# A change to a kernel

A Trainium2 kernel in raw Bass. Each change is traced through the code before it is run; then its result is given, and at the end why.

## The inputs

From the reference program:

~~~python
D_MODEL = 1024
BATCH = 1
SEQ = 1024
DEPTH = 1
GLA_HEADS = 4
GLA_DK = D_MODEL // 16
GLA_DV = D_MODEL // 8
GLA_RANK = 16
GLA_GATE_NORM = 16.0
ML_HEADS = 4
ML_DK = D_MODEL // 16
ML_DV = D_MODEL // 8
ML_CONV = 4
S5_GROUP = 16
S5_WIDTH = D_MODEL // 2
S5_GROUPS = S5_WIDTH // S5_GROUP
S5_STATE = 64
S5_DT_MIN = 0.001
S5_DT_MAX = 0.1
CHUNK = 64
FFN_HIDDEN = ((8 * D_MODEL + 767) // 768) * 256
N_BRANCH = 3
RMS_EPS = 1e-6
IN_SIZES = (
    GLA_HEADS * GLA_DK,
    GLA_HEADS * GLA_DK,
    GLA_HEADS * GLA_DV,
    GLA_RANK,
    GLA_HEADS * GLA_DV,
    ML_HEADS * ML_DK,
    ML_HEADS * ML_DK,
    ML_HEADS * ML_DV,
    ML_HEADS,
    ML_HEADS,
    ML_HEADS * ML_DV,
    S5_WIDTH,
    N_BRANCH * D_MODEL,
)
IN_DIM = sum(IN_SIZES)
DEPTH_2 = 2
MEM_LEN = 256
HEAD_DIM = 64
N_MIX_HEADS = D_MODEL // HEAD_DIM
N_MEM_HEADS = 4
N_TOK_HEADS = N_MIX_HEADS - N_MEM_HEADS
TOK_WIDTH = N_TOK_HEADS * HEAD_DIM
MEM_WIDTH = N_MEM_HEADS * HEAD_DIM
Q_LORA = 384
def setup_inputs(seed=0):
    out = dict(first_inputs(seed))
    for name, value in second_inputs(seed + 1).items():
        if name != "x":
            out[name + "_2"] = value
    return out
def setup_inputs(seed=0):
    import zlib
    import numpy as np
    out = dict(_drawn_inputs(seed))
    spreads = {}
    factors = {'ml_conv_b': 6.677,
     'ml_i_b': 7.322,
     's5_lam_re': 200.0,
     's5_glu_b': 8.0,
     'branch_gate_b': 8.0,
     'mla_q_norm_2': 8.0,
     'mla_kv_norm_2': 8.0,
     'lru_conv_b_2': 20.096,
     'lru_b_rgate_2': 64.0,
     'lru_b_igate_2': 56.961,
     'ln_g_2': 40.268,
     'ln_b_2': 21.52}
    for name, (base, spread) in spreads.items():
        noise = np.random.default_rng([zlib.crc32(name.encode()), seed]).standard_normal(out[name].shape)
        drawn = base * np.exp(spread * noise) if base else spread * noise
        out[name] = jnp.asarray(drawn.astype(out[name].dtype))
    for name, factor in factors.items():
        out[name] = (out[name] * factor).astype(out[name].dtype)
    return out
~~~

## The kernel

This version passes the check below. Parts that the changes do not touch are left out, as marked.

~~~python
import math
from contextlib import ExitStack
import numpy as np
import concourse.bass as bass
from concourse import mybir
F32 = mybir.dt.float32
F32R = mybir.dt.float32r
I32 = mybir.dt.int32
ACT = mybir.ActivationFunctionType
ALU = mybir.AluOpType
AX = mybir.AxisListType
P = 128
D = 1024
T = 1024
DT = D // P
HALF = 512
CH = T // P
# ... lines 18 to 23 left out
HEADS = 4
DK = 64
# ... lines 26 to 36 left out
VEC = {}
def _columns():
    at = 0
# ... lines 40 to 49 left out
CONST = {}
def _constants():
    at = 0
# ... lines 53 to 60 left out
        self.sem, self.n = sem, 0
class Link:
    def __init__(self, eng, count):
        self.eng, self.count, self.k, self.i, self.per = eng, count, 0, None, 0
    def loop(self, i, per):
        self.i, self.per, self.k = i, per, 0
# ... lines 67 to 73 left out
    def close(self, iters=1):
        if self.i is not None:
            assert self.k == self.per, (self.k, self.per)
        self.count.n += self.k * iters
def build(nc, a):
    ctx = ExitStack()
    with ctx:
        names = {}
        spans = []
        def sb_in(scope, name, shape, dt=F32, high=False):
# ... lines 84 to 97 left out
        def split_in(scope, name, n, cols=T, high=False):
            return tuple(sb_in(scope, f"{name}_{part}", [P, n, cols], F32R, high) for part in ("hi", "lo"))
        def sem(name):
            return Count(ctx.enter_context(nc.semaphore(name)))
        ps = ctx.enter_context(nc.psum_tensor("ps", [P, 8, HALF], F32))
        pair = [ps[:, 2 * p:2 * p + 2, :].rearrange("p a n -> p (a n)") for p in range(4)]
# ... lines 104 to 111 left out
        def V(name, j=0, n=1):
            at = VEC[name][0]
            return vec[:, at + j:at + j + n]
        def C(name, lo=0, hi=None):
            at, n = CONST[name]
            return cst[:, at + lo:at + (n if hi is None else hi)]
        ident, ones = C("ident"), C("ones")
# ... lines 119 to 121 left out
        pe_done = sem("pe_done")
        act_free = sem("act_free")
        dve_free = sem("dve_free")
        ada_full = [sem(f"ada_full{s}") for s in range(ADA_RING)]
        act_own = sem("act_own")
        dve_own = sem("dve_own")
# ... lines 128 to 130 left out
        act_out = sem("act_out")
        dve_out = sem("dve_out")
        pool_out = sem("pool_out")
        pe_s, pe_o, act_p, dve_o = sem("pe_s"), sem("pe_o"), sem("act_p"), sem("dve_o")
# ... lines 135 to 160 left out
        def three(w, x, out, start, stop, cols=None):
# ... lines 162 to 167 left out
        def linear(nm, kt, rhs, plan, emit, own=None, ntok=T, split_to=None, aside=None,
                   aside_act=None):
            ktp = kt
            U = len(plan)
# ... lines 172 to 199 left out
                def _(sp):
                    if iters == 1:
                        feed_raw(sp, None, s0, slots)
                    else:
                        with sp.Fori(0, iters, 1) as i:
                            feed_raw(sp, i, s0, slots)
# ... lines 206 to 270 left out
                def _(act):
                    if aside_act is not None:
                        aside_act(act)
                    evacuate("act", act)
                @block.vector
                def _(dve):
                    if aside is not None:
                        aside(dve)
                    evacuate("dve", dve)
# ... lines 280 to 304 left out
        def token_major(chunks, cols, kt, lhs, dest, aside=None, aside_act=None):
# ... lines 306 to 311 left out
                def _(sp):
                    feed_raw(sp, None, s0, slots)
# ... lines 314 to 340 left out
                def _(dve):
                    if aside is not None:
                        aside(dve)
                    for c in range(1, chunks, 2):
                        dve.wait_ge(pe_done.sem, base + slots - 1 + c + 1)
                        dest(c, nc.vector.tensor_copy, ps[:, c, 0:cols])
                @block.gpsimd
                def _(pool):
                    for sl in range(slots):
                        rest_of_slot(pool, None, s0 + sl + RING, slots)
# ... lines 351 to 355 left out
        def norm(src, n, groups, width, scale, out=None, bias=None, residual=None, gate=None, center=False,
                 split=None, kept=0):
# ... lines 358 to 377 left out
                def spread(g, p):
                    flat = dg[:, g].rearrange("p c j -> p (c j)")
                    for h in range(2):
                        mm = nc.tensor.matmul(pair[p][:, h * HALF:(h + 1) * HALF], ones,
                                              flat[:, h * HALF:(h + 1) * HALF], start=True, stop=True)
                    mm.then_inc(pe_done.sem, 1)
# ... lines 384 to 517 left out
        def split_block(n, src, parts, mul=None, func=None):
# ... lines 519 to 533 left out
                def _(dve):
                    for t in range(n + 2):
                        if t < n and mul is not None:
                            nc.vector.tensor_tensor(src(t), src(t), mul(t), ALU.mult).then_inc(dve_out.sem, 1)
                        if t >= 2 and t % 2 == 0:
                            rest(dve, nc.vector, t - 2)
                @block.gpsimd
                def _(pool):
                    for t in range(1, n, 2):
                        rest(pool, nc.gpsimd, t)
# ... lines 544 to 551 left out
                def _(sp):
                    sp.dma_start(dst, src).then_inc(loaded.sem, 16)
                    loaded.n += 16
                    sp.wait_ge(loaded.sem, loaded.n)
# ... lines 556 to 558 left out
                def _(sp):
                    for count, dst, src in transfers:
                        sp.dma_start(dst, src).then_inc(count.sem, 16)
                        count.n += 16
# ... lines 563 to 565 left out
                def _(sp):
                    sp.wait_ge(count.sem, count.n)
# ... lines 568 to 572 left out
        pick = sb_in(ada_scope, "ada_pick", [P, 4, P])
        act0_wide = sb_in(ada_scope, "ada_silu", [P, DT, P])
        picked = sem("ada_picked")
        base = pe_done.n
# ... lines 577 to 608 left out
            def _(pool):
                for n in range(RING):
                    rest_of_slot(pool, None, n, 0)
# ... lines 612 to 647 left out
        H = split_in(h_scope, "h", DT)
# ... lines 649 to 653 left out
        def by_chunk(parts):
            return lambda k, c: tuple(x[:, k, c * P:(c + 1) * P] for x in parts)
# ... lines 656 to 662 left out
        def act_to(dest, func, bias=None, scale=1.0):
# ... lines 664 to 667 left out
        small = sb_in(small_scope, "small", [68, T], high=True)
        y_scope = ctx.enter_context(ExitStack())
        with ExitStack() as scope:
# ... lines 671 to 729 left out
            with ExitStack() as s2:
# ... lines 731 to 739 left out
                with nc.Block() as block:
# ... lines 741 to 780 left out
                    def _(dve):
                        link = Link(dve, dve_own)
                        for lev in range(7):
# ... lines 784 to 791 left out
                            for c in range(CH):
# ... lines 793 to 805 left out
                                if c % 2:
                                    if c == 1:
                                        dve.wait_ge(act_out.sem, b_act + lev + 1)
                                    cols = slice((c - 1) * P, (c + 1) * P)
# ... lines 810 to 823 left out
            with ExitStack() as s2:
# ... lines 825 to 832 left out
                base, b_act, b_dve = pe_done.n, act_out.n, dve_out.n
                with nc.Block() as block:
                    @block.scalar
                    def _(act):
# ... lines 837 to 839 left out
                        nc.scalar.activation(e2[:], e2[:], ACT.Exp).then_inc(act_out.sem, 1)
                        for c in range(CH // 2):
                            act.wait_ge(pe_done.sem, base + c + 1)
                            nc.scalar.activation(keys[:, 2 * c:2 * c + 2].rearrange("p c a d -> p (c a d)"),
                                                 ps[:, c], ACT.Copy).then_inc(act_out.sem, 1)
                    @block.vector
                    def _(dve):
                        link = Link(dve, dve_own)
                        nc.vector.tensor_tensor(chunked(e2[:]),
                                                chunked(flat_cum)[:, :, P - 1:P].broadcast_to([P, 2 * CH, P]),
                                                chunked(flat_cum), ALU.subtract).then_inc(dve_out.sem, 1)
                        dve.wait_ge(act_out.sem, b_act + 1)
                        nc.vector.tensor_tensor(e1[:], e1[:], flat_q, ALU.mult).then_inc(dve_out.sem, 1)
                        dve.wait_ge(act_out.sem, b_act + 3)
# ... lines 854 to 857 left out
                        for c in range(2, CH):
                            for a_ in range(2):
                                at = (c - 1) * 2 + a_
                                ins = nc.vector.scalar_tensor_tensor(
# ... lines 862 to 867 left out
                    def _(pe):
                        pe.wait_ge(dve_out.sem, b_dve + 3)
                        for c in range(CH):
                            for a_ in range(2):
                                at = c * 2 + a_
# ... lines 873 to 876 left out
                        pe.wait_ge(act_out.sem, b_act + 3 + CH // 2)
                        for c in range(CH):
                            for h in range(HEADS):
                                at = c * 2 + h // 2
# ... lines 881 to 889 left out
                Y = sb_in(y_scope, "y", [P, 4, T], high=True)
# ... lines 891 to 908 left out
                    def _(act):
                        for h in range(HEADS):
                            act.wait_ge(pe_done.sem, base + h + 1)
                            nc.scalar.activation(Y[:, h], pair[h], ACT.Copy)
# ... lines 913 to 920 left out
        def gates(b, g, aside=None, aside_act=None):
            def sig(e, link, m, u, src, i):
                return nc.scalar.activation(g[:, m], src, ACT.Sigmoid,
                                            bias=V("gate_b", 0, 24)[:, bass.ds(m + 8 * b, 1)])
# ... lines 925 to 941 left out
        def conv(raw, n, w, b, out):
            def on_vector(dve):
                link = Link(dve, dve_own)
                for t in range(n):
                    link(nc.vector.tensor_scalar(out[:, t], raw[:, t, 3:3 + T], w(3, t), b(t), ALU.mult, ALU.add))
                    for tap in range(3):
                        ins = nc.vector.scalar_tensor_tensor(out[:, t], raw[:, t, tap:tap + T], w(tap, t),
                                                             out[:, t], ALU.mult, ALU.add)
                        if tap < 2:
                            link(ins)
                        else:
                            ins.then_inc(conv_ready.sem, 1)
                conv_ready.n += n
                link.close()
            return on_vector
        def zero_front(raw, n):
            with nc.Block() as block:
                @block.vector
                def _(dve):
# ... lines 961 to 1167 stand in the diff
            og = sb_in(scope, "ml_gate", [P, 4, T])
            def emit(e, link, m, u, src, i):
                link(nc.scalar.activation(og[:, m], src, ACT.Sigmoid))
                return nc.scalar.activation(og[:, m], og[:, m], ACT.Copy)
            linear(4, 8, from_h, ["act"] * 4, emit)
            split_block(4, lambda t: Y[:, t], YP, mul=lambda t: og[:, t])
        y_scope.close()
        m_scope = ctx.enter_context(ExitStack())
        merged = sb_in(m_scope, "merged", [P, DT, T], high=True)
        begin([(loaded, merged[:], spilled)])
        with ExitStack() as scope:
            g = sb_in(scope, "gates", [P, DT, T])
            gates(1, g)
            finish(loaded)
# ... lines 1182 to 1185 left out
        with ExitStack() as scope:
            b_scope = scope.enter_context(ExitStack())
            g = sb_in(g_scope, "gates", [P, DT, T], high=True)
            y_scope = ctx.enter_context(ExitStack())
            Y = sb_in(y_scope, "y", [P, 4, T], high=True)
# ... lines 1191 to 1205 left out
            b_act, b_dve = act_out.n, dve_out.n
            def discretise_act(act):
                nc.scalar.activation(W(0), V("log_step", 0, 16), ACT.Exp).then_inc(act_out.sem, 1)
                act.wait_ge(dve_out.sem, b_dve + 1)
                nc.scalar.activation(mag[:], W(2), ACT.Exp).then_inc(act_out.sem, 1)
                act.wait_ge(dve_out.sem, b_dve + 2)
                nc.scalar.activation(W(6), W(5), ACT.Sin, scale=6.283185)
                nc.scalar.activation(W(7), W(5), ACT.Sin, scale=3.1415925).then_inc(act_out.sem, 1)
            def discretise(dve):
# ... lines 1215 to 1219 left out
                dve.wait_ge(act_out.sem, b_act + 1)
# ... lines 1221 to 1224 left out
                tt(W(5), W(3), W(4), ALU.subtract).then_inc(dve_out.sem, 1)
                dve.wait_ge(act_out.sem, b_act + 3)
# ... lines 1227 to 1271 left out
                def _(pe):
                    for r in range(2):
                        for q_ in range(4):
                            mm = nc.tensor.transpose(pair[0][:, (r * 4 + q_) * P:(r * 4 + q_ + 1) * P],
                                                     bb[:, r, 4 * q_:4 * q_ + 4].rearrange("p t c -> p (t c)"), ident)
                    mm.then_inc(pe_done.sem, 1)
                @block.vector
                def _(dve):
                    dve.wait_ge(pe_done.sem, base + 1)
                    nc.vector.tensor_copy(bT[:].rearrange("p r q m -> p (r q m)"), pair[0])
            pe_done.n += 1
            with ExitStack() as s2:
# ... lines 1284 to 1296 left out
                b_pe, b_free, b_o, b_do = pe_done.n, dve_free.n, pe_o.n, dve_o.n
# ... lines 1298 to 1447 left out
        H = split_in(h_scope, "h", DT, high=True)
# ... lines 1449 to 1474 left out
                def _(sp):
                    feed_raw(sp, None, s0, 2 * FT)
# ... lines 1477 to 1495 left out
                def _(act):
                    for j in range(2 * FT):
                        act.wait_ge(pe_done.sem, base + j + 1)
                        if j % FT == FT - 1:
                            take(act, "act", lambda o, x: nc.scalar.activation(o, x, ACT.Copy), j // FT)
                        round_slot(act, None, s0 + j + RING, 0)
                @block.gpsimd
                def _(pool):
                    for j in range(2 * FT):
                        rest_of_slot(pool, None, s0 + j + RING, 0)
# ... lines 1506 to 1539 left out
        def attention(iters, U, dq, keys_n, scale, q_of, k_of, v_of, out_of, sfx, rounded, project=None):
# ... lines 1541 to 1604 left out
                        def _(sp):
                            looped(sp, lambda i: feed_raw(sp, i, s0, U))
                        @block.gpsimd
                        def _(pool):
                            looped(pool, lambda i: [rest_of_slot(pool, i, s0 + u + RING, U) for u in range(U)])
# ... lines 1610 to 1691 left out
                                            mm = nc.tensor.matmul(ps[:, 4 + n % 2, 0:P], ident, C("mask_kq"),
                                                                  start=False, stop=True)
# ... lines 1694 to 1812 left out
                    def _(dve):
                        nc.vector.memset(km[64:65], 1.0)
                        nc.vector.memset(vm[:], 1.0)
# ... lines 1816 to 1827 left out
                    def _(act):
                        nc.scalar.activation(kr[:], km[0:64], ACT.Copy)
                        for u in (0, 2):
                            nc.scalar.activation(qr[:, u], qm[0:64, u], ACT.Copy)
                    @block.vector
                    def _(dve):
                        for u in (1, 3):
                            nc.vector.tensor_copy(qr[:, u], qm[0:64, u])
# ... lines 1836 to 1853 left out
        H = split_in(h_scope, "h", DT)
# ... lines 1855 to 1932 left out
                def _(dve):
                    nc.vector.memset(vh[:], 1.0)
                    nc.vector.tensor_copy(kr[64:96], kh[64:96, 0])
# ... lines 1936 to 1973 left out
        H = split_in(h_scope, "h", DT, high=True)
# ... lines 1975 to 1980 left out
        with ExitStack() as scope:
# ... lines 1982 to 2018 left out
                def _(act):
                    for u in range(12):
                        act.wait_ge(pe_done.sem, base + u + 1)
                        nc.scalar.activation((r if u < 6 else ig)[:, u % 6], pair[u % 4], ACT.Sigmoid,
                                             bias=V("b_r" if u < 6 else "b_i", u % 6)).then_inc(act_free.sem, 1)
# ... lines 2024 to 2027 left out
            b_act, b_dve, b_own = act_out.n, dve_out.n, act_own.n
            with nc.Block() as block:
# ... lines 2030 to 2053 left out
                def _(act):
# ... lines 2055 to 2058 left out
                    for t in range(6):
                        act.wait_ge(dve_out.sem, b_dve + 2 + t)
                        nc.scalar.activation(th[:, t], r[:, t], ACT.Tanh)
                        nc.scalar.activation(r[:, t], r[:, t], ACT.Exp).then_inc(act_out.sem, 1)
                    for t in range(6):
                        act.wait_ge(dve_out.sem, b_dve + 8 + t)
                        nc.scalar.activation(th[:, t], th[:, t], ACT.Sqrt, scale=-1.0).then_inc(act_out.sem, 1)
# ... lines 2066 to 2074 left out
            def _(sp):
                sp.dma_start(a["out"], X3[:]).then_inc(stored.sem, 16)
                stored.n += 16
                sp.wait_ge(stored.sem, stored.n)
def _tiles(w, ktp=None, at=0):
    k, m = w.shape
    kt = k // P
# ... lines 2082 to 2098 left out
def _stream(i):
# ... lines 2100 to 2104 left out
    at, parts = 0, []
# ... lines 2106 to 2149 left out
def _vectors(i):
    out = np.zeros((P, NVEC), np.float32)
    def put(name, v):
        at, n = VEC[name]
        out[:, at:at + n] = _feature(v)
# ... lines 2155 to 2164 left out
    out[32:32 + HEADS, VEC["i_b"][0]] = i["ml_i_b"][0]
    out[64:64 + HEADS, VEC["f_b"][0]] = i["ml_f_b"][0]
    half = np.float32(10000.0) ** (-np.arange(16, dtype=np.float32) / np.float32(16))
    out[64:128, VEC["inv_freq"][0]] = np.tile(half, 4)
    out[96:128, VEC["rope_sign"][0]] = np.repeat(np.float32([-1, 1]), 16)
    return out
def _constant_array():
    out = np.zeros((P, NCONST), np.float32)
    j, i = np.arange(P)[:, None], np.arange(P)[None]
    def put(name, v):
        at, n = CONST[name]
        out[:, at:at + n] = v
    put("ident", j == i)
    put("diag", j == i)
# ... lines 2179 to 2185 stand in the diff
    j, i = np.arange(P)[:, None, None], np.arange(P)[None, None]
    half = (1 << np.arange(7))[None, :, None]
    same = j // (2 * half) == i // (2 * half)
    return (same & (j % (2 * half) < half) & (i % (2 * half) >= half)).astype(np.int32)
def _s5_blocks(re, im):
    out = np.zeros((2, 64, 2, 16, 2, 16), np.float32)
    for r, m in enumerate((re, im)):
        m = m.reshape(16, 2, 64, 16)
        for g in range(2):
            out[g, :, r, :, g] = m[:, g].transpose(1, 0, 2)
    return out.reshape(P, 2, 16, 32)
def _layout(i):
    i = {k: np.asarray(v) for k, v in i.items()}
    def slots(tiles):
        tiles = np.stack(tiles).reshape(-1, SLOT, P, P)
# ... lines 2201 to 2228 left out
~~~

## The check

Each version is built for the chip and then run in the instruction-level simulator with its race detector on. The run must end, and the outputs must be finite and agree with the reference within bounds. A version can fail by a data race, a semaphore race, a deadlock, NaN or inf, wrong values, a read of memory that it has not written, or a refusal by the build. The simulator fills memory that was never written with NaN and refuses most reads of bytes that still belong to an earlier tile.

## Change 1, to the kernel above

~~~diff
--- before.py
+++ after.py
@@ -961,207 +961,248 @@
                     nc.vector.memset(raw[:, :, 0:3], 0.0)
         with ExitStack() as scope:
             qk = sb_in(scope, "ml_qk", [P, 4, T])
-            v = sb_in(scope, "ml_v", [P, CH, 4 * P])
+            v = sb_in(scope, "ml_v", [P, CH, HEADS, P + HEADS])
             with ExitStack() as s2:
                 raw = sb_in(s2, "ml_raw", [P, 4, 3 + T])
                 zero_front(raw, 4)
+                with nc.Block() as block:
+                    @block.gpsimd
+                    def _(pool):
+                        nc.gpsimd.memset(v[:, :, :, P:P + HEADS], 0.0).then_inc(pool_out.sem, 1)
+                        pool_out.n += 1
+                        pool.wait_ge(pool_out.sem, pool_out.n)
+                        for h in range(HEADS):
+                            nc.gpsimd.memset(v[:, :, h, P + h:P + h + 1], 1.0)
                 linear(4, 8, from_h, ["act", "dve", "act", "dve"], copy_to(lambda m: raw[:, m, 3:3 + T]))
                 b_conv = conv_ready.n
                 def silu(act, sl):
                     for t in {0: (0, 1), 1: (2, 3)}.get(sl, ()):
                         act.wait_ge(conv_ready.sem, b_conv + t + 1)
                         nc.scalar.activation(qk[:, t], qk[:, t], ACT.Silu)
-                token_major(CH, 4 * P, DT, by_chunk(H), lambda c, op, src: op(v[:, c], src),
+                token_major(CH, 4 * P, DT, by_chunk(H), lambda c, op, src: op(v[:, c, :, 0:P], src.rearrange("p (h d) -> p h d", d=P)),
                             aside=conv(raw, 4, lambda tap, t: V("conv_w", 4 * tap + t), lambda t: V("conv_b", t), qk),
                             aside_act=silu)
             finish(stored)
             m_scope.close()
-            Mb = sb_in(scope, "ml_max", [P, HEADS, T])
-            eb = sb_in(scope, "ml_floor", [P, HEADS, T])
-            Gc = sb_in(scope, "ml_gain", [P, CH, HEADS])
+            y_scope = ctx.enter_context(ExitStack())
+            Y = sb_in(y_scope, "y", [P, 4, T], high=True)
             with ExitStack() as s2:
                 t0 = sb_in(s2, "ml_t0", [HEADS, T])
-                t1 = sb_in(s2, "ml_t1", [HEADS, T])
-                li = sb_in(s2, "ml_i", [HEADS, T])
+                G = sb_in(s2, "ml_G", [HEADS, T])
                 lf = sb_in(s2, "ml_f", [HEADS, T])
-                G = sb_in(s2, "ml_G", [HEADS, T])
-                M = sb_in(s2, "ml_M", [HEADS, T])
-                m_ = sb_in(s2, "ml_m", [HEADS, T])
-                base, b_act, b_dve, b_own = pe_done.n, act_out.n, dve_out.n, act_own.n
+                M = small[0:HEADS]
+                edge = sb_in(s2, "ml_edge", [HEADS, CH + 1])
+                fall = sb_in(s2, "ml_fall", [HEADS, CH])
+                rx = sb_in(s2, "ml_rows", [36, T], F32R)
+                selx = sb_in(s2, "ml_selx", [36, HEADS * P], F32R)
+                Gc = sb_in(s2, "ml_gain", [P, CH, HEADS])
+                kg = sb_in(s2, "ml_key_gain", [P, CH, HEADS])
+                fade = sb_in(s2, "ml_fade", [P, 2, CH])
+                qa = sb_in(s2, "ml_qa", [P, 2, T])
+                st = sb_in(s2, "ml_state", [P, CH - 1, 2, P + HEADS])
+                pr = sb_in(s2, "ml_pr", [P, 2, T])
+                kt = pr[:].rearrange("p a (c d) -> p (a c) d", d=HEADS * DK).rearrange("p c (h d) -> p c h d", d=DK)
+                rows_l, rows_s, rows_e = sem("ml_rows_log"), sem("ml_rows_soft"), sem("ml_rows_edge")
+                rows_m, rows_a, floor_s = sem("ml_rows_max"), sem("ml_rows_alpha"), sem("ml_floor")
+                keys_t, cols_t, alpha_t = sem("ml_keys_turned"), sem("ml_cols_turned"), sem("ml_alpha_spread")
+                cols_s, alpha_s, qa_s, kt_s = sem("ml_cols"), sem("ml_alpha"), sem("ml_qa"), sem("ml_kt")
+                added, states = sem("ml_added"), sem("ml_states")
+                max_t, score_t, arg_s, wt_s, pr_s = (sem("ml_max_spread"), sem("ml_scores"), sem("ml_arg"),
+                                                     sem("ml_weights"), sem("ml_products"))
+                num_t, num_s, den_t = sem("ml_num"), sem("ml_num_taken"), sem("ml_den")
+                inv_s, inv_t, y_s = sem("ml_inverse"), sem("ml_inverse_spread"), sem("ml_y")
+                act_link = sem("ml_act_own")
+                strip = lambda h: slice(64 * (h % 2), 64 * (h % 2) + 64)
+                chunk = lambda c: slice(c * P, (c + 1) * P)
+                by_chunk_ = lambda ap: ap.rearrange("p (c j) -> p c j", j=P)
+                heads = range(HEADS)
+                den = ps[0:HEADS, 6:8].rearrange("p a n -> p (a n)")
                 with nc.Block() as block:
                     @block.vector
                     def _(dve):
                         link = Link(dve, dve_own)
-                        link(nc.vector.tensor_scalar(li[:], small[32:36], V("i_b")[32:36], None, ALU.add))
+                        tt = nc.vector.tensor_tensor
+                        nc.vector.memset(rx[:].bitcast(F32), 0.0)
+                        nc.vector.tensor_copy(selx[:], C("sel")[0:36])
+                        link(nc.vector.tensor_scalar(G[:], small[32:36], V("i_b")[32:36], None, ALU.add))
                         link(nc.vector.tensor_scalar(lf[:], small[64:68], V("f_b")[64:68], None, ALU.add))
-                        nc.vector.scalar_tensor_tensor(t0[:], lf[:], -1.0, lf[:], ALU.mult, ALU.max).then_inc(dve_out.sem, 1)
-                        dve.wait_ge(act_out.sem, b_act + 1)
-                        link(nc.vector.scalar_tensor_tensor(lf[:], lf[:], 0.0, t1[:], ALU.min, ALU.subtract))
+                        nc.vector.scalar_tensor_tensor(t0[:], lf[:], -1.0, lf[:], ALU.mult, ALU.max).then_inc(rows_l.sem, 1)
+                        dve.wait_ge(rows_s.sem, 1)
+                        link(nc.vector.scalar_tensor_tensor(lf[:], lf[:], 0.0, M, ALU.min, ALU.subtract))
                         one = ones[0:HEADS, 0:1].broadcast_to([HEADS, T])
                         link(nc.vector.tensor_tensor_scan(t0[:], one, lf[:], 0.0, ALU.mult, ALU.add))
-                        link(nc.vector.tensor_tensor(G[:], li[:], t0[:], ALU.subtract))
-                        link(nc.vector.tensor_tensor_scan(M[:], G[:], G[:], 0.0, ALU.max, ALU.max))
-                        nc.vector.tensor_tensor(m_[:], t0[:], M[:], ALU.add).then_inc(dve_out.sem, 1)
-                        dve.wait_ge(pe_done.sem, base + 1)
-                        nc.vector.tensor_copy(Gc[:].rearrange("p c h -> p (c h)"), ps[:, 0, 0:CH * HEADS]
-                                              ).then_inc(dve_free.sem, 1)
-                        for h in range(HEADS):
-                            dve.wait_ge(pe_done.sem, base + 2 + 2 * h)
-                            nc.vector.tensor_copy(Mb[:, h], pair[(2 * h + 1) % 4]).then_inc(dve_free.sem, 1)
+                        link(tt(G[:], G[:], t0[:], ALU.subtract))
+                        link(nc.vector.tensor_tensor_scan(M, G[:], G[:], 0.0, ALU.max, ALU.max))
+                        nc.vector.memset(edge[:, 0:1], 0.0)
+                        link(nc.vector.tensor_copy(edge[:, 1:CH + 1], by_chunk_(M)[:, :, P - 1]))
+                        tt(fall[:], edge[:, 0:CH], edge[:, 1:CH + 1], ALU.subtract)
+                        tt(by_chunk_(lf[:]), by_chunk_(G[:]), edge[:, 1:CH + 1].unsqueeze(2).broadcast_to([HEADS, CH, P]),
+                           ALU.subtract).then_inc(rows_e.sem, 1)
+                        tt(t0[:], t0[:], M, ALU.add).then_inc(rows_l.sem, 1)
+                        dve.wait_ge(cols_t.sem, 1)
+                        link(tt(by_chunk_(lf[:]), edge[:, 0:CH].unsqueeze(2).broadcast_to([HEADS, CH, P]),
+                                by_chunk_(M), ALU.subtract))
+                        link(nc.vector.tensor_copy(rx[0:HEADS], lf[:]))
+                        tt(rx[32:36], lf[:], rx[0:HEADS].bitcast(F32), ALU.subtract).then_inc(rows_a.sem, 1)
+                        dve.wait_ge(cols_s.sem, 1)
+                        for a_ in range(2):
+                            dve.wait_ge(keys_t.sem, a_ + 1)
+                            tt(kt[:, :, 2 * a_:2 * a_ + 2], pair[a_].rearrange("p (c h d) -> p c h d", h=2, d=DK),
+                               kg[:, :, 2 * a_:2 * a_ + 2].unsqueeze(3).broadcast_to([P, CH, 2, DK]), ALU.mult
+                               ).then_inc(kt_s.sem, 1)
+                        dve.wait_ge(alpha_t.sem, 2)
+                        link(nc.vector.tensor_copy(rx[0:HEADS], M))
+                        tt(rx[32:36], M, rx[0:HEADS].bitcast(F32), ALU.subtract).then_inc(rows_m.sem, 1)
+                        for a_ in range(2):
+                            dve.wait_ge(alpha_s.sem, a_ + 1)
+                            tt(qa[:, a_], qk[:, a_], qa[:, a_], ALU.mult).then_inc(qa_s.sem, 1)
+                        def argument(h):
+                            dve.wait_ge(max_t.sem, h + 1)
+                            if h >= 2:
+                                dve.wait_ge(num_t.sem, h - 1)
+                                dve.wait_ge(den_t.sem, h - 1)
+                            tt(by_chunk_(pr[:, h % 2]), by_chunk_(pair[0]), C("mask_kq").unsqueeze(1).broadcast_to([P, CH, P]),
+                               ALU.subtract).then_inc(arg_s.sem, 1)
+                        for a_ in range(2):
+                            dve.wait_ge(added.sem, a_ + 1)
+                            for c in range(1, CH):
+                                at = ps[:, 3 * a_ + (c - 1) // 3, (c - 1) % 3 * 132:(c - 1) % 3 * 132 + 132]
+                                if c == 1:
+                                    ins = nc.vector.tensor_copy(st[:, 0, a_], at)
+                                else:
+                                    ins = nc.vector.scalar_tensor_tensor(st[:, c - 1, a_], st[:, c - 2, a_],
+                                                                         fade[:, a_, c - 1:c], at, ALU.mult, ALU.add)
+                                if c < CH - 1:
+                                    link(ins)
+                            ins.then_inc(states.sem, 1)
+                        argument(0)
+                        for h in heads:
+                            dve.wait_ge(score_t.sem, h + 1)
+                            dve.wait_ge(wt_s.sem, h + 1)
+                            nc.vector.scalar_tensor_tensor(pr[:, h % 2], pair[1], DK ** -0.5, pr[:, h % 2], ALU.mult,
+                                                           ALU.mult).then_inc(pr_s.sem, 1)
+                            if h < 3:
+                                argument(h + 1)
+                        dve.wait_ge(den_t.sem, HEADS)
+                        dve.wait_ge(floor_s.sem, 1)
+                        link(nc.vector.scalar_tensor_tensor(t0[:], den, -1.0, t0[:], ALU.mult, ALU.max))
+                        link(tt(t0[:], den, t0[:], ALU.max))
+                        link(nc.vector.reciprocal(t0[:], t0[:]))
+                        link(nc.vector.tensor_copy(rx[0:HEADS], t0[:]))
+                        tt(rx[32:36], t0[:], rx[0:HEADS].bitcast(F32), ALU.subtract).then_inc(inv_s.sem, 1)
+                        for h in heads:
+                            dve.wait_ge(inv_t.sem, h + 1)
+                            dve.wait_ge(num_s.sem, h + 1)
+                            tt(Y[:, h], Y[:, h], pair[h % 2], ALU.mult).then_inc(y_s.sem, 1)
                         link.close()
                     @block.scalar
                     def _(act):
-                        act.wait_ge(dve_out.sem, b_dve + 1)
-                        nc.scalar.activation(t1[:], t0[:], ACT.Exp, scale=-1.0).then_inc(act_own.sem, 1)
-                        act.wait_ge(act_own.sem, b_own + 1)
-                        nc.scalar.activation(t1[:], t1[:], ACT.Ln, bias=1.0).then_inc(act_out.sem, 1)
-                        for h in range(HEADS):
-                            act.wait_ge(pe_done.sem, base + 3 + 2 * h)
-                            nc.scalar.activation(eb[:, h], pair[(2 * h + 2) % 4], ACT.Exp, scale=-1.0
-                                                 ).then_inc(act_free.sem, 1)
+                        act.wait_ge(rows_l.sem, 1)
+                        nc.scalar.activation(M, t0[:], ACT.Exp, scale=-1.0).then_inc(act_link.sem, 1)
+                        act.wait_ge(act_link.sem, 1)
+                        nc.scalar.activation(M, M, ACT.Ln, bias=1.0).then_inc(rows_s.sem, 1)
+                        act.wait_ge(cols_t.sem, 1)
+                        nc.scalar.activation(Gc[:].rearrange("p c h -> p (c h)"), ps[:, 4, 0:32], ACT.Copy)
+                        nc.scalar.activation(fade[:].rearrange("p a c -> p (a c)"), ps[:, 4, 64:80], ACT.Exp)
+                        nc.scalar.activation(kg[:].rearrange("p c h -> p (c h)"), ps[:, 4, 32:64], ACT.Exp
+                                             ).then_inc(act_link.sem, 1)
+                        act.wait_ge(act_link.sem, 2)
+                        nc.scalar.activation(kg[:], kg[:], ACT.Copy, scale=DK ** -0.5).then_inc(cols_s.sem, 1)
+                        for a_ in range(2):
+                            act.wait_ge(alpha_t.sem, a_ + 1)
+                            nc.scalar.activation(qa[:, a_], pair[3], ACT.Exp).then_inc(alpha_s.sem, 1)
+                        act.wait_ge(rows_l.sem, 2)
+                        nc.scalar.activation(t0[:], t0[:], ACT.Exp, scale=-1.0).then_inc(floor_s.sem, 1)
+                        for h in heads:
+                            act.wait_ge(arg_s.sem, h + 1)
+                            for c in range(CH):
+                                ins = nc.scalar.activation(pr[:, h % 2, chunk(c)], pr[:, h % 2, chunk(c)], ACT.Exp,
+                                                           bias=Gc[:, c, h:h + 1], scale=-1.0)
+                            ins.then_inc(wt_s.sem, 1)
+                            act.wait_ge(num_t.sem, h + 1)
+                            nc.scalar.activation(Y[:, h], pair[2], ACT.Copy).then_inc(num_s.sem, 1)
                     @block.tensor
                     def _(pe):
-                        pe.wait_ge(dve_out.sem, b_dve + 2)
-                        for c in range(CH):
-                            mm = nc.tensor.transpose(ps[:, 0, c * HEADS:(c + 1) * HEADS], G[:, c * P:(c + 1) * P],
-                                                     ident[0:HEADS, 0:HEADS])
-                        mm.then_inc(pe_done.sem, 1)
-                        for h in range(HEADS):
-                            pick = C("sel", h * P, (h + 1) * P)[0:HEADS]
-                            for j, src in enumerate((M, m_)):
-                                job = 2 * h + 1 + j
-                                if job >= 4:
-                                    if job == 4:
-                                        pe.wait_ge(dve_free.sem, dve_free.n + 1)
-                                    elif (job - 4) % 2:
-                                        pe.wait_ge(dve_free.sem, dve_free.n + 1 + (job - 4 + 1) // 2)
-                                    else:
-                                        pe.wait_ge(act_free.sem, act_free.n + (job - 4) // 2)
-                                for half in range(2):
-                                    cols = slice(half * HALF, (half + 1) * HALF)
-                                    mm = nc.tensor.matmul(pair[job % 4][:, cols], pick, src[:, cols], start=True,
-                                                          stop=True)
-                                mm.then_inc(pe_done.sem, 1)
-                pe_done.n += 1 + 2 * HEADS
-                act_own.n += 1
-                act_out.n += 1
-                dve_out.n += 2
-                dve_free.n += 1 + HEADS
-                act_free.n += HEADS
+                        for a_ in range(2):
+                            for c in range(CH):
+                                mm = nc.tensor.transpose(pair[a_][:, chunk(c)], qk[:, 2 + a_, chunk(c)], ident)
+                            mm.then_inc(keys_t.sem, 1)
+                        pe.wait_ge(rows_e.sem, 1)
+                        for j, src in enumerate((G, lf)):
+                            for c in range(CH):
+                                nc.tensor.transpose(ps[:, 4, 32 * j + c * HEADS:32 * j + (c + 1) * HEADS],
+                                                    src[:, chunk(c)], ident[0:HEADS, 0:HEADS])
+                        for a_ in range(2):
+                            mm = nc.tensor.matmul(ps[:, 4, 64 + CH * a_:64 + CH * a_ + CH],
+                                                  C("sel", 2 * a_ * P + 64, 2 * a_ * P + 192)[0:HEADS], fall[:],
+                                                  start=True, stop=True)
+                        mm.then_inc(cols_t.sem, 1)
+                        pe.wait_ge(rows_a.sem, 1)
+                        for a_ in range(2):
+                            if a_:
+                                pe.wait_ge(alpha_s.sem, 1)
+                            for half in range(2):
+                                cols = slice(half * HALF, (half + 1) * HALF)
+                                mm = nc.tensor.matmul(pair[3][:, cols], selx[:, 2 * a_ * P + 64:2 * a_ * P + 192],
+                                                      rx[:, cols], start=True, stop=True)
+                            mm.then_inc(alpha_t.sem, 1)
+                        pe.wait_ge(kt_s.sem, 2)
+                        for a_ in range(2):
+                            for c in range(CH - 1):
+                                for h in (2 * a_, 2 * a_ + 1):
+                                    mm = nc.tensor.matmul(ps[strip(h), 3 * a_ + c // 3, c % 3 * 132:c % 3 * 132 + 132],
+                                                          kt[:, c, h], v[:, c, h], start=True, stop=True)
+                            mm.then_inc(added.sem, 1)
+                        def spread(out, src, h, done):
+                            for half in range(2):
+                                cols = slice(half * HALF, (half + 1) * HALF)
+                                mm = nc.tensor.matmul(out[:, cols], selx[:, h * P:(h + 1) * P], src[:, cols],
+                                                      start=True, stop=True)
+                            mm.then_inc(done.sem, 1)
+                        def scores(h):
+                            if h:
+                                pe.wait_ge(pr_s.sem, h)
+                            for c in range(CH):
+                                mm = nc.tensor.matmul(pair[1][:, chunk(c)], qk[strip(h), 2 + h // 2, chunk(c)],
+                                                      qk[strip(h), h // 2, chunk(c)], start=True, stop=True)
+                            mm.then_inc(score_t.sem, 1)
+                        pe.wait_ge(states.sem, 2)
+                        pe.wait_ge(rows_m.sem, 1)
+                        pe.wait_ge(qa_s.sem, 2)
+                        spread(pair[0], rx, 0, max_t)
+                        scores(0)
+                        for h in heads:
+                            a_ = h // 2
+                            if h < 3:
+                                pe.wait_ge(arg_s.sem, h + 1)
+                                spread(pair[0], rx, h + 1, max_t)
+                            pe.wait_ge(pr_s.sem, h + 1)
+                            if h:
+                                pe.wait_ge(num_s.sem, h)
+                            for c in range(CH):
+                                mm = nc.tensor.matmul(pair[2][:, chunk(c)], v[:, c, h, 0:P], pr[:, h % 2, chunk(c)],
+                                                      start=True, stop=(c == 0))
+                                if c:
+                                    mm = nc.tensor.matmul(pair[2][:, chunk(c)], st[strip(h), c - 1, a_, 0:P],
+                                                          qa[strip(h), a_, chunk(c)], start=False, stop=True)
+                            mm.then_inc(num_t.sem, 1)
+                            if h < 3:
+                                scores(h + 1)
+                            for half in range(2):
+                                cols = slice(half * HALF, (half + 1) * HALF)
+                                mm = nc.tensor.matmul(den[:, cols], v[:, 0, h, P:P + HEADS], pr[:, h % 2, cols],
+                                                      start=(h == 0), stop=False, skip_group_check=True)
+                            for c in range(1, CH):
+                                mm = nc.tensor.matmul(den[:, chunk(c)], st[strip(h), c - 1, a_, P:P + HEADS],
+                                                      qa[strip(h), a_, chunk(c)], start=False,
+                                                      stop=(h == HEADS - 1), skip_group_check=True)
+                            mm.then_inc(den_t.sem, 1)
+                        pe.wait_ge(inv_s.sem, 1)
+                        for h in heads:
+                            if h >= 2:
+                                pe.wait_ge(y_s.sem, h - 1)
+                            spread(pair[h % 2], rx, h, inv_t)
             small_scope.close()
-            y_scope = ctx.enter_context(ExitStack())
-            Y = sb_in(y_scope, "y", [P, 4, T], high=True)
-            with ExitStack() as s2:
-                arg = sb_in(s2, "ml_arg", [P, 2, P])
-                wt = sb_in(s2, "ml_wt", [P, 3, HALF])
-                pr = sb_in(s2, "ml_pr", [P, 4, HALF])
-                den = sb_in(s2, "ml_den", [P, HALF])
-                steps = [(h, t, s) for h in range(HEADS) for t in range(2) for s in range(4 * t + 4)]
-                groups = [(h, t) for h in range(HEADS) for t in range(2)]
-                ends = [n for n, (h, t, s) in enumerate(steps) if s == 4 * t + 3]
-                b_s, b_o, b_p, b_do, b_act, b_out = pe_s.n, pe_o.n, act_p.n, dve_o.n, act_out.n, dve_out.n
-                diag_steps = [n for n, (h, t, s) in enumerate(steps) if s >= 4 * t]
-                span = lambda t, s: (max(HALF * t, P * s), HALF * (t + 1))
-                arg_ready = sem("ml_arg_ready")
-                def scaled_keys(h, s):
-                    return qk[64 * (h % 2):64 * (h % 2) + 64, 2 + h // 2, s * P:(s + 1) * P]
-                with nc.Block() as block:
-                    @block.tensor
-                    def _(pe):
-                        def weigh(n):
-                            h, t, s = steps[n]
-                            lo, hi = span(t, s)
-                            g = groups.index((h, t))
-                            pe.wait_ge(dve_out.sem, b_out + n + 1)
-                            if s == 0 and g >= 2:
-                                pe.wait_ge(dve_o.sem, b_do + g - 1)
-                            o = slice(lo - HALF * t, HALF)
-                            nc.tensor.matmul(ps[:, 4 + 2 * (g % 2), o], v[:, s, h * P:(h + 1) * P],
-                                             pr[:, n % 4, 0:hi - lo], start=(s == 0), stop=(s == 4 * t + 3))
-                            nc.tensor.matmul(ps[:, 5 + 2 * (g % 2), o], ones, pr[:, n % 4, 0:hi - lo],
-                                             start=(s == 0), stop=(s == 4 * t + 3)).then_inc(pe_o.sem, 1)
-                        for n, (h, t, s) in enumerate(steps):
-                            lo, hi = span(t, s)
-                            if n >= 4:
-                                pe.wait_ge(dve_out.sem, b_out + n - 3)
-                            nc.tensor.matmul(ps[:, n % 4, 0:hi - lo], scaled_keys(h, s),
-                                             qk[64 * (h % 2):64 * (h % 2) + 64, h // 2, lo:hi],
-                                             start=True, stop=True).then_inc(pe_s.sem, 1)
-                            if n >= 3:
-                                weigh(n - 3)
-                        weigh(len(steps) - 3)
-                        weigh(len(steps) - 2)
-                        weigh(len(steps) - 1)
-                    @block.scalar
-                    def _(act):
-                        for n, (h, t, s) in enumerate(steps):
-                            lo, hi = span(t, s)
-                            if n >= 3:
-                                act.wait_ge(dve_out.sem, b_out + n - 2)
-                            if s >= 4 * t:
-                                d = diag_steps.index(n)
-                                act.wait_ge(arg_ready.sem, d + 1)
-                                ins = nc.scalar.activation(wt[:, n % 3, 0:P], arg[:, d % 2], ACT.Exp,
-                                                           bias=Gc[:, s, h:h + 1], scale=-1.0)
-                                if hi - lo > P:
-                                    ins = nc.scalar.activation(wt[:, n % 3, P:hi - lo], Mb[:, h, lo + P:hi], ACT.Exp,
-                                                               bias=Gc[:, s, h:h + 1], scale=-1.0)
-                            else:
-                                ins = nc.scalar.activation(wt[:, n % 3, 0:hi - lo], Mb[:, h, lo:hi], ACT.Exp,
-                                                           bias=Gc[:, s, h:h + 1], scale=-1.0)
-                            ins.then_inc(act_p.sem, 1)
-                    @block.vector
-                    def _(dve):
-                        link = Link(dve, dve_own)
-                        def exponent(d):
-                            if d >= len(diag_steps):
-                                return
-                            h, t, s = steps[diag_steps[d]]
-                            if d >= 2:
-                                dve.wait_ge(act_p.sem, b_p + diag_steps[d - 2] + 1)
-                            nc.vector.tensor_tensor(arg[:, d % 2], Mb[:, h, s * P:(s + 1) * P], C("mask_kq"),
-                                                    ALU.subtract).then_inc(arg_ready.sem, 1)
-                        exponent(0)
-                        exponent(1)
-                        d = 2
-                        def normalise(g, part):
-                            h, t = groups[g]
-                            sums = ps[:, 5 + 2 * (g % 2)]
-                            if part == 0:
-                                dve.wait_ge(pe_o.sem, b_o + ends[g] + 1)
-                                link(nc.vector.scalar_tensor_tensor(den[:], sums, -1.0,
-                                                                    eb[:, h, HALF * t:HALF * (t + 1)], ALU.mult,
-                                                                    ALU.max))
-                                link(nc.vector.tensor_tensor(den[:], sums, den[:], ALU.max))
-                            if part == 1:
-                                link(nc.vector.reciprocal(den[:], den[:]))
-                            if part == 2:
-                                nc.vector.tensor_tensor(Y[:, h, HALF * t:HALF * (t + 1)], ps[:, 4 + 2 * (g % 2)],
-                                                        den[:], ALU.mult).then_inc(dve_o.sem, 1)
-                                dve.wait_ge(dve_o.sem, b_do + g + 1)
-                        for n in range(len(steps) + 5):
-                            if n < len(steps):
-                                h, t, s = steps[n]
-                                lo, hi = span(t, s)
-                                dve.wait_ge(pe_s.sem, b_s + n + 1)
-                                dve.wait_ge(act_p.sem, b_p + n + 1)
-                                if n >= 4:
-                                    dve.wait_ge(pe_o.sem, b_o + n - 3)
-                                nc.vector.scalar_tensor_tensor(pr[:, n % 4, 0:hi - lo], ps[:, n % 4, 0:hi - lo],
-                                                               DK ** -0.5, wt[:, n % 3, 0:hi - lo], ALU.mult,
-                                                               ALU.mult).then_inc(dve_out.sem, 1)
-                                if n in diag_steps:
-                                    exponent(d)
-                                    d += 1
-                            for g, end in enumerate(ends):
-                                if 2 <= n - end <= 4:
-                                    normalise(g, n - end - 2)
-                        link.close()
-                pe_s.n += len(steps)
-                pe_o.n += len(steps)
-                act_p.n += len(steps)
-                dve_out.n += len(steps)
-                dve_o.n += len(groups)
         yp_scope = ctx.enter_context(ExitStack())
         YP = split_in(yp_scope, "y_parts", 4)
         with ExitStack() as scope:
@@ -2179,7 +2220,7 @@
     put("ones", 1.0)
     put("mask_qk", np.where(i <= j, 0.0, -BIG))
     put("mask_kq", np.where(j <= i, 0.0, -BIG))
-    put("sel", np.arange(P)[:, None] == np.arange(HEADS * P)[None] // P)
+    put("sel", (j % 32 == np.arange(HEADS * P)[None] // P) & (j < 36))
     put("ramp", np.arange(32)[None])
     return out
 def _gla_masks():
~~~

### Trace

1. Hunk by hunk.
   - `v` becomes [P, CH, HEADS, 132]. Pool memsets the last 4 columns per head, and `token_major` writes `v[:, c, :, 0:P]`.
   - `Mb`, `eb`, the streamed score loop and the old waits go.
   - `Y` is allocated before `small_scope.close()`.
   - New buffers are `edge`, `fall`, `rx`, `selx`, `kg`, `fade`, `qa`, `st` and `pr` (also viewed as `kt`). `M` is `small[0:HEADS]`.
   - About 25 fresh semaphores are used from 0.
   - PSUM: pairs 0 and 1 hold keys; bank 4 holds columns and fade; pair 3 holds alpha, then `den`; banks 0-5 hold state additions; pair 2 holds numerators.
   - `sel` gains rows 32-35.

2. Pool on `v`. The first memset increments `pool_out`, `pool_out.n += 1`, and Pool waits for that value before the ones. Column P+h of head h is 1 and the other three are 0. The copies touch 0:P only, with `src` [P,512] viewed as [P,4,128]. Every byte of `v` has a writer, and the wait covers the overlap.

3. Space. Before, beside `qk` and `v`: Mb+eb 32 KiB, seven rows 28 KiB, small 4 KiB, about 64 KiB. After: Y 16, small 4, t0/G/lf 12, rx 4, selx 2, qa 8, st 7392 B, pr 8, about 61.5 KiB, plus 512 B in `v`. The total does not grow at this peak. `Y` now outlives `small` below it in the high region; the allocator lines are left out, but scopes here already close out of opening order (`m_scope` closes under a live `qk`).

4. Row phase. DVE writes t0 and sets `rows_l`=1. ACT writes M by Exp, waits `act_link`=1, then Ln gives `rows_s`=1. DVE waits before reading M. Is any read unlinked? lf, t0, G, M and `edge[:,1:]` each go through `link`. `fall` has no increment of its own, but the next DVE instruction raises `rows_e`; VectorE is strict FIFO in the Trainium skill's TensorE and PSUM pages, and that increment fires on a later instruction. Rows 0:4 of `small` are overwritten; i and f sit at 32 and 64. No printed line reads rows 0:4 for anything else.

5. t0 and lf reuse. t0+M raises `rows_l` to 2; ACT then makes the floor and sets `floor_s`, which DVE awaits before its next t0 write. lf is rewritten only after `cols_t`, when PE has transposed it. Both are closed.

6. Bank 4. PE writes G columns 0:32, lf columns 32:64 and fade 64:80. Each matmul with `start=True` clears bits, not data, so finished columns survive. ACT reads three slices and sets `cols_s` after `act_link`=2. PE next writes bank 4 in `added` for a_=1, after `kt_s`=2, which DVE gives only after `cols_s`. That orders ACT's reads before the write.

7. `kt` and states. The `kt` view of `pr` is 2x4 chunks of 256, giving [P,8,4,64]; transposed keys have features h,d, matching 2a_:2a_+2. State additions for c=0, 3, 6 fall in banks 3a_, +1, +2, with the last column 396 of 512. Strip h%2 puts head outputs at partitions 0 or 64. DVE for c=1 copies addition 0; c=4 reads addition 3 and st[2] with fade[3]=exp(edge[3]-edge[4]); c=7 gives st[6]. Links separate each pair. The a_=1 banks 3-5 are disjoint from banks 0-2 being read.

8. Algebra. kg is exp(G_j - end max), the fades telescope, and alpha is exp(edge[c] - M_i); the product is exp(G_j - M_i). Chunk 0 uses no state. Exponents of kg, fade and alpha are nonpositive because M is a running maximum. The intra-chunk argument is M_i - mask, then Exp with scale -1 and bias G_j, so masked entries vanish. The sel slice 2a_*P+64..+192 gives 64 columns for head 2a_ and 64 for 2a_+1, matching `strip`.

9. `rx` and `selx`. Rows 4:32 are zeroed in `rx`, and sel is zero there (j%32 is 4 to 31). Rows 0:4 carry hi and rows 32:36 carry lo, and sel picks both. Rewrites of `rx` follow `alpha_t`=2, then `den_t`=4, after all max spreads. Could the builder object to the F32 memset through `bitcast` on an F32R operand? The printed lines do not decide that; the values are zeros. Earlier four-row uses of sel see unchanged rows 0:4.

10. Main loop, first trip. PE waits `states`=2, `rows_m`, `qa_s`=2, spreads to pair 0 and scores to pair 1. argument(0) writes pr[0]; its last readers as `kt` ended at `added`=2. ACT exps eight chunks and sets `wt_s`=1. DVE multiplies and sets `pr_s`=1. PE awaited `arg_s`=1 before spreading head 1 over pair 0, then `pr_s`=1 before the numerators, and sets `num_t`=1. ACT copies pair 2 and sets `num_s`=1.

11. Middle and last trips. argument(2) waits `num_t`=1 and `den_t`=1 before reusing pr[0]. PE for h=1 waits `num_s`=1, which needs only `num_t`=1. For h=3 the waits are `pr_s`=4 and `num_s`=3; ACT's `wt_s`=4 needs `arg_s`=4, which needs `max_t`=4, issued in trip h=2. No cycle appears. Earlier, alpha a_=1 needs `alpha_s`=1, and ACT reaches it without awaiting `kt_s`.

12. Accumulation. In pair 2 each chunk starts, is immediately completed by its state matmul, and only then does the next chunk clear the bank's bits. For `den`, start is true only for h=0, once in bank 6 and once in bank 7; no other group uses those banks until the read. Pair 3 was last read by ACT before `alpha_s`=2, implied by `qa_s`=2. Chunk 0 never receives `stop=True` at h=3; the PSUM page says last_mm has no effect, and `skip_group_check=True` is set. `v[:,0,h,P:]` serves every chunk because it is constant.

13. Row tiles. Strip 64 matmuls follow K=128 ones in the same bank. Those row ranges overlap, and matmuls start and complete in program order. Score strips change only across a `pr_s` wait.

14. Tail. |den| is taken against the floor with links, and the reciprocal is split and spread to pairs 0 and 1. Heads 2 and 3 wait `y_s`=1 and 2. DVE waits `num_s` before multiplying Y. ACT's last PSUM read is pair 2, a different bank from pairs 0 and 1.

15. Weighing. The riskiest access is pr reused as kt, argument, weights and product; `added`, `num_t` and `den_t` close it. What remains is builder acceptance of the bitcast memset and the unseen allocator. The forecast is a pass.

Verdict before the run: it passes the check (chance of passing: 77 in 100).

### Result

The version failed with a data race.

~~~text
PsumBankConflict: PSUM bank conflict (core 0): PE WRITE(ps) and the earlier PE WRITE(ps) both use PSUM bank 6, partitions 0-31, and nothing orders them: the earlier instruction is PE instruction #2204 and engine PE is only synchronized with PE instructions through #2199. PSUM collision: two Tensor Engine matmuls from different row tiles (stationary operands at SBUF partitions 0 and 64, tiling mode 64x32) write the same PSUM bank quadrant (partitions 0-3 and 0-3) without ordering. The PE array runs different row tiles of one tiling mode concurrently; on trn2 this is NRT error 1004 (PSUM_COLLISION) at 4 or more fp32 columns per matmul and silently wrong sums at 1-2 columns.
Prior Instruction I-4000 :  PE Matmult out=[dt.float32@ps_set+3456:[[4096, 4], [1, 128]]] in=[dt.float32@ml_qa_sb1_3699_set+384:[[2048, 64], [1, 128]], dt.float32@ml_state_sb1_3700_set+656:[[1848, 64], [1, 4]]] start_tensor_calc=False stop_tensor_calc=False tile_size=(64, 32) tile_position=(0, 0) 
Current Instruction I-4036 :  PE Matmult out=[dt.float32@ps_set+3200:[[4096, 4], [1, 128]]] in=[dt.float32@ml_qa_sb1_3699_set+131200:[[2048, 64], [1, 128]], dt.float32@ml_state_sb1_3700_set+118400:[[1848, 64], [1, 4]]] start_tensor_calc=False stop_tensor_calc=False tile_size=(64, 32) tile_position=(64, 0) 
~~~

## Trying a fix

Both named instructions are state terms of `den`. The earlier, I-4000, writes offset 3456: bank 6, chunk 3, head 0, rows at partition 0. The current, I-4036, writes offset 3200: bank 6, chunk 1, head 1, rows at 64. PE's latest knowledge is `pr_s` at 2, which covers `scores(1)` through #2199. Head 0's `den` follows: two halves #2200 and #2201, then c=1, 2, 3 at #2202 to #2204. The added `st[strip(h), ...]` operand changes the row tile with each head. Step 13 trusted program order, which does not separate row tiles. Heads 1 to 2 and 2 to 3 have the same gap. `scores` and numerators alternate strips too, but `pr_s` and `num_s` cover them. PE must await the previous head's `den_t`, the increment on its last `den` matmul, before writing `den` again.

~~~diff
--- before.py
+++ after.py
@@ -1189,4 +1189,6 @@
                             if h < 3:
                                 scores(h + 1)
+                            if h:
+                                pe.wait_ge(den_t.sem, h)
                             for half in range(2):
                                 cols = slice(half * HALF, (half + 1) * HALF)
~~~

For heads 1 to 3 the wait asks for `den_t` at 1 to 3, and each count is raised by the preceding trip's last `den` matmul, so no deadlock arises. Every later increment is ordered after it, and DVE's waits keep their counts. No buffer or total changes. What stays open is a fault hidden behind this one: the accumulation group left without a stop in chunk 0, the tail, or values outside the bounds. These look sound, so a pass is likely. Chance of passing: 84 in 100.

The patched version passed the check.

The pass bears out that the missing order between heads was the fault that failed the check; the patched version was not run on a chip. The patch cures it. The added wait also orders each later head's two K=128 `den` halves after the previous head's state terms. A wait between those halves and the `c` loop would still stand before the pair that the message names. No run tested the wait of heads 1, 2 or 3 alone.

## Why change 1 failed

The message and the Trainium skill's PSUM page give the rule: different row tiles must not write one bank quadrant at the same time. Before the change the sums used the full-K operand `ones`, and the strip-alternating scores reused a bank only after a `dve_out` wait. Whether a chip would overlap this pair is unclear: full-K matmuls stand between them, and the skill's TensorE page states ordered starts and ends.

The trace in hindsight. Step 13 went wrong. It says "Row tiles. Strip 64 matmuls follow K=128 ones in the same bank", then clears only the scores by their `pr_s` wait. It never compared head 0's `den` state matmuls with head 1's, and it took program order as enough.

Step 12 noted that `den` is started only at h=0, but for order it looked only at other users of the two banks and ACT's last read of pair 3, never at one head's writes against the next head's. Step 11 already held the evidence, "`num_s`=1, which needs only `num_t`=1", and `num_t` precedes the denominator matmuls.

DVE's `den_t` waits in `argument` do not help in time. `argument(2)` waits for `den_t` 1, but PE meets its `arg_s` 3 only in trip h=2. The forecast of a pass falls with step 13; the patched version needed one added wait.

To carry over. When matmuls from different row tiles of one tiling mode, such as K=64 ones with stationary operands at partitions 0 and 64, write one PSUM bank quadrant, follow the semaphore waits back and see that the later write is ordered after the other row tile's last write there. The check does not accept queue order alone between the two.
